# A change to a kernel

A Trainium2 kernel in Tile. Each change is traced through the code before it is run; then its result is given, and at the end why.

## The inputs

From the reference program:

~~~python
D_MODEL = 1024
BATCH = 1
SEQ = 256
DEPTH = 1
ATTN_HEADS = 8
HEAD_DIM = D_MODEL // 16
ATTN_WIDTH = ATTN_HEADS * HEAD_DIM
ROPE_DIM = HEAD_DIM // 4
ROPE_THETA = 500000.0
MOBA_BLOCK = 256
MOBA_TOP_K = 3
QUERY_CHUNK = 64
POOL_WINDOWS = (2, 4, 8, 16)
POOL_GROUPS = len(POOL_WINDOWS)
POOL_WIDTH = D_MODEL // 2
POOL_GROUP_DIM = POOL_WIDTH // POOL_GROUPS
N_BRANCHES = 2
IN_WIDTH = 3 * ATTN_WIDTH + POOL_WIDTH + N_BRANCHES * D_MODEL
D_FF = 2816
CONV_WIDTH = 3
EPS = 1e-6
NEG_INF = -1e30
kernel_name = "hybrid_moba_pool_convffn"
_drawn_inputs = setup_inputs
def setup_inputs(seed: int = 0) -> dict:
    key = jax.random.key(seed)
    ks = jax.random.split(key, 17)
    L = DEPTH
    f32 = jnp.float32
    def nrm(k, shape, scale):
        return jax.random.normal(k, shape, f32) * scale
    return {
        "x": nrm(ks[0], (BATCH, SEQ, D_MODEL), 1.0),
        "norm_mix_g": 1.0 + nrm(ks[1], (L, D_MODEL), 0.02),
        "w_in": nrm(ks[2], (L, D_MODEL, IN_WIDTH), D_MODEL ** -0.5),
        "b_gate": nrm(ks[3], (L, N_BRANCHES * D_MODEL), 0.1),
        "q_norm_g": 1.0 + nrm(ks[4], (L, HEAD_DIM), 0.02),
        "k_norm_g": 1.0 + nrm(ks[5], (L, HEAD_DIM), 0.02),
        "w_pool": nrm(ks[6], (L, POOL_GROUPS, POOL_GROUP_DIM, POOL_GROUP_DIM), POOL_GROUP_DIM ** -0.5),
        "pool_scale": 1.0 + nrm(ks[7], (L, POOL_WIDTH), 0.1),
        "w_branch_attn": nrm(ks[8], (L, ATTN_WIDTH, D_MODEL), ATTN_WIDTH ** -0.5),
        "w_branch_pool": nrm(ks[9], (L, POOL_WIDTH, D_MODEL), POOL_WIDTH ** -0.5),
        "w_out": nrm(ks[10], (L, D_MODEL, D_MODEL), D_MODEL ** -0.5),
        "norm_ffn_g": 1.0 + nrm(ks[11], (L, D_MODEL), 0.02),
        "w_up": nrm(ks[12], (L, D_MODEL, 2 * D_FF), D_MODEL ** -0.5),
        "conv_w": nrm(ks[13], (L, CONV_WIDTH, 2 * D_FF), CONV_WIDTH ** -0.5),
        "conv_b": nrm(ks[14], (L, 2 * D_FF), 0.02),
        "w_down": nrm(ks[15], (L, D_FF, D_MODEL), D_FF ** -0.5),
    }
def setup_inputs(seed=0):
    import zlib
    import numpy as np
    out = dict(_drawn_inputs(seed))
    spreads = {}
    factors = {'norm_mix_g': 4.839,
     'b_gate': 3.091,
     'q_norm_g': 8.0,
     'k_norm_g': 8.0,
     'norm_ffn_g': 4.003,
     'conv_b': 4.211}
    for name, (base, spread) in spreads.items():
        noise = np.random.default_rng([zlib.crc32(name.encode()), seed]).standard_normal(out[name].shape)
        drawn = base * np.exp(spread * noise) if base else spread * noise
        out[name] = __import__('jax').numpy.asarray(drawn.astype(out[name].dtype))
    for name, factor in factors.items():
        out[name] = (out[name] * factor).astype(out[name].dtype)
    return out
~~~

## The kernel

This version passes the check below. Lines that stand in the diff are not repeated here, as marked.

~~~python
from contextlib import ExitStack
import concourse.bass as bass
import concourse.tile as tile
from concourse import mybir
from concourse.masks import make_identity
from concourse._compat import with_exitstack
F32 = mybir.dt.float32
F32R = mybir.dt.float32r
AF = mybir.ActivationFunctionType
ALU = mybir.AluOpType
AX = mybir.AxisListType
P = 128
S = 256
NT = S // P
D = 1024
KD = D // P
H = 8
DH = 64
AW = H * DH
KA = AW // P
PW = 512
NG = 4
WINDOWS = (2, 4, 8, 16)
FF = 2816
KF = FF // P
ROPE = 16
HALF = ROPE // 2
EPS = 1e-6
NEG = -1e30
CH = 2048
C_FFN = 0
C_BG = C_FFN + KD
C_PS = C_BG + 2 * KD
C_CW = C_PS + NG
C_CB = C_CW + 3 * 2 * KF
C_QG = C_CB + 2 * KF
C_KG = C_QG + DH
C_COS = C_KG + DH
# ... lines 39 to 44 stand in the diff
    nc = tc.nc
    const = ctx.enter_context(tc.tile_pool(name="const", bufs=1))
    raw_p = ctx.enter_context(tc.tile_pool(name="raw", bufs=4))
    whi_p = ctx.enter_context(tc.tile_pool(name="whi", bufs=4))
    wlo_p = ctx.enter_context(tc.tile_pool(name="wlo", bufs=4))
# ... lines 50 to 93 stand in the diff
    nc.gpsimd.memset(mask, 0.0)
    nc.gpsimd.affine_select(out=mask[:, 1:3, :], in_=mask[:, 1:3, :], compare_op=ALU.is_ge, fill=NEG,
                            base=0, pattern=[[0, 2], [-1, P]], channel_multiplier=1)
# ... lines 97 to 158 stand in the diff
        ss = tmp.tile([P, H], F32, tag="ss", name=f"ss_{name}{t}")
        nc.vector.tensor_reduce(ss, q2, axis=AX.X, op=ALU.add)
# ... lines 161 to 177 stand in the diff
        flat = qg.rearrange("p h d -> p (h d)")
# ... lines 179 to 196 stand in the diff
        for k in range(KD):
            sl = slice(k * 256 + c * P, k * 256 + (c + 1) * P)
            mm3(ps[:, 0:S], (hi[:, sl], lo[:, sl]), (xhi[:, k, :], xlo[:, k, :]), k == 0, k == KD - 1)
        return ps
    poolh = act.tile([P, NG, S], F32R, tag="poolh", name="poolh")
    pooll = act.tile([P, NG, S], F32R, tag="pooll", name="pooll")
    PAD = 16
    def pool_group(g, ps):
        w = WINDOWS[g]
        u = tmp.tile([P, PAD + S], F32, tag="pu", name=f"pu{g}")
        nc.gpsimd.memset(u[:, 0:PAD], 0.0)
        nc.vector.tensor_tensor(u[:, PAD:], ps[:, 0:S], R1, ALU.mult)
        cur, step = u, 1
        while step < w:
            nxt = tmp.tile([P, PAD + S], F32, tag=f"pw{step % 3}", bufs=2, name=f"pw{g}_{step}")
# ... lines 212 to 247 stand in the diff
        nc.vector.tensor_reduce(mx[:, 1, :], sm[:, :, 0:S], axis=AX.X, op=ALU.max)
        nc.vector.tensor_reduce(mx[:, 0, :], sm[:, :, S:3 * P], axis=AX.X, op=ALU.max)
        nc.vector.tensor_scalar(mx, mx, -(DH ** -0.5), None, op0=ALU.mult)
# ... lines 251 to 269 stand in the diff
            h = 2 * hp + j
            cs = slice(h * DH, (h + 1) * DH)
            nc.tensor.matmul(pov[:, 0, j, :], pT[:, j, S:3 * P], vn[:, 0, cs], start=True, stop=True)
            nc.tensor.matmul(pov[:, 1, j, :], pT[:, j, 0:P], vn[:, 0, cs], start=True, stop=False)
# ... lines 274 to 309 stand in the diff
        for k in range(4):
# ... lines 311 to 406 stand in the diff
def _layout(np, x, norm_mix_g, w_in, b_gate, q_norm_g, k_norm_g, w_pool, pool_scale, w_branch_attn,
            w_branch_pool, w_out, norm_ffn_g, w_up, conv_w, conv_b, w_down):
    def cols(v):
        return v.reshape(-1, P).T
    def every(v):
        return np.broadcast_to(v.reshape(1, -1), (P, v.size))
    w_in = w_in[0]
    wqkv = _tiles(np, w_in[:, :3 * AW], 512).reshape(3, P, 2, CH).transpose(0, 2, 1, 3).reshape(6, P, CH)
    wpg = _tiles(np, w_in[:, 3 * AW:], 256).reshape(-1, P, CH)
    up = w_up[0].reshape(D, 2, KF, P).transpose(0, 2, 1, 3).reshape(D, 2 * FF)
    f = np.float32
    inv = np.power(f(500000.0), -(np.arange(HALF, dtype=f) / f(HALF))).astype(f)
    ang = np.arange(S, dtype=f)[:, None] * inv[None, :]
    cos, sin = np.cos(ang).astype(f), np.sin(ang).astype(f)
    cc = np.concatenate([cos, cos], 1).reshape(NT, P, ROPE).transpose(1, 0, 2).reshape(P, -1)
    ss = np.concatenate([-sin, sin], 1).reshape(NT, P, ROPE).transpose(1, 0, 2).reshape(P, -1)
    par = np.concatenate([cols(norm_ffn_g[0]), cols(b_gate[0]), cols(pool_scale[0]),
                          cols(conv_w[0]), cols(conv_b[0]),
                          every(q_norm_g[0]), every(k_norm_g[0]), cc, ss], axis=1)
    return {
        "xT": x[0].T.reshape(KD, P, S).transpose(1, 0, 2),
        "gmix": cols(norm_mix_g[0]),
        "par": par,
        "wqkv": wqkv,
        "wpg": wpg,
        "wpool": w_pool[0].transpose(1, 0, 2).reshape(P, NG * P),
        "wba": _tiles(np, w_branch_attn[0], 512).reshape(2, P, CH),
        "wbp": _tiles(np, w_branch_pool[0], 512).reshape(2, P, CH),
        "wout": _tiles(np, w_out[0], 256).reshape(4, P, CH),
        "wup": _tiles(np, up, 256).reshape(KF, P, CH),
        "wdn": w_down[0].reshape(KF // 2, 2, P, D).transpose(0, 2, 1, 3).reshape(KF // 2, P, CH),
    }
def kernel(**inputs):
    import numpy as np
    import concourse.bacc as bacc
    from concourse.bass_utils import run_bass_kernel_spmd
    nc = bacc.Bacc("TRN2", target_bir_lowering=False, num_devices=1)
    arrays, args = {}, []
    for name, a in _layout(np, **{k: np.asarray(v) for k, v in inputs.items()}).items():
        a = np.ascontiguousarray(a)
        arrays[f"in_{name}"] = a
        args.append(nc.dram_tensor(f"in_{name}", a.shape, mybir.dt.from_np(a.dtype), kind="ExternalInput").ap())
    args.append(nc.dram_tensor("out_T", (P, KD, S), F32, kind="ExternalOutput").ap())
    with tile.TileContext(nc) as tc:
        hybrid_layer_kernel(tc, *args)
    r = run_bass_kernel_spmd(nc, [arrays], core_ids=[0])
    got = r.results[0]["out_T"]
    return np.ascontiguousarray(got.transpose(2, 1, 0).reshape(1, S, D))
~~~

## The check

Each version is built for the chip and then run in the instruction-level simulator with its race detector on. The run must end, and the outputs must be finite and agree with the reference within bounds. A version can fail by a data race, a semaphore race, a deadlock, NaN or inf, wrong values, a read of memory that it has not written, or a refusal by the build. The simulator fills memory that was never written with NaN and refuses most reads of bytes that still belong to an earlier tile. Tile gives a tile its slot at its first write; tiles of one tag take their slots in the order in which the code first writes them, while other ready work may be reordered; a deadlock over slots is found when the kernel is built. The race detector takes semaphore waits and drains, with what follows from them, as order. Queue order serves between TensorE's matmuls and transposes, except in the row-tile case below; on another engine it does not order a compute instruction's write after an earlier compute instruction's read, whatever the distance. It also counts as data races, when nothing orders them, two engines on one PSUM bank and 32-partition quadrant, reads included; two matmuls from different row tiles of one tiling mode into one bank and quadrant; and two Pool instructions in which different Q7 cores both read or both write the same 16 partitions, the cores being counted from each operand's start partition. A wait on an engine's compute instruction covers its earlier compute instructions. Most reads of SBUF or PSUM bytes last written under another tensor's name are refused, padding included.

## Change 1, to the kernel above

~~~diff
--- before.py
+++ after.py
@@ -39,6 +39,7 @@
 C_SIN = C_COS + NT * ROPE
 C_END = C_SIN + NT * ROPE
 LAG = 3
+WARM = 12
 @with_exitstack
 def hybrid_layer_kernel(ctx: ExitStack, tc: tile.TileContext, xT_d, gmix_d, par_d, wqkv_d, wpg_d,
                         wpool_d, wba_d, wbp_d, wout_d, wup_d, wdn_d, out_d):
@@ -50,44 +51,100 @@
     act = ctx.enter_context(tc.tile_pool(name="act", bufs=1))
     mm = ctx.enter_context(tc.tile_pool(name="mm", bufs=4, space=bass.MemoryType.PSUM))
     ps2 = ctx.enter_context(tc.tile_pool(name="ps2", bufs=2, space=bass.MemoryType.PSUM))
+    mixer = ExitStack()
+    tmp = mixer.enter_context(tc.tile_pool(name="tmp", bufs=2))
     def bank(name):
         return mm.tile([P, 512], F32, tag="mm", name=name)
-    def split(hi, lo, src, scale=None):
+    def high(hi, src, scale=1.0):
+        nc.scalar.activation(hi, src, AF.Copy, scale=scale)
+    def low(lo, hi, src, scale=None):
         if scale is None:
-            nc.scalar.activation(hi, src, AF.Copy)
             nc.vector.tensor_tensor(lo, src, hi.bitcast(F32), ALU.subtract)
         else:
-            nc.scalar.activation(hi, src, AF.Copy, scale=scale)
             nc.vector.scalar_tensor_tensor(lo, src, scale, hi.bitcast(F32), ALU.mult, ALU.subtract)
-    def weights(src, name, parts=1, shape=None, n=CH):
-        raw = raw_p.tile([P, CH], F32, tag="raw", name=f"raw_{name}")
-        hi = whi_p.tile([P, CH], F32R, tag="whi", name=f"hi_{name}")
-        lo = wlo_p.tile([P, CH], F32R, tag="wlo", name=f"lo_{name}")
-        step = n // parts
-        for i in range(parts):
-            sl = slice(i * step, (i + 1) * step)
-            nc.sync.dma_start(out=raw[:, sl], in_=src[:, sl])
-        for i in range(parts):
-            sl = slice(i * step, (i + 1) * step)
-            split(hi[:, sl], lo[:, sl], raw[:, sl])
-        return hi, lo
     def mm3(out, st, mv, start, stop, **kw):
         (sh, sl), (mh, ml) = st, mv
         nc.tensor.matmul(out, sh, mh, start=start, stop=False, **kw)
         nc.tensor.matmul(out, sh, ml, start=False, stop=False, **kw)
         nc.tensor.matmul(out, sl, mh, start=False, stop=stop, **kw)
-    mixer = ExitStack()
-    tmp = mixer.enter_context(tc.tile_pool(name="tmp", bufs=2))
+    order = [("q", wqkv_d[c]) for c in range(2)] + [("k", wqkv_d[2 + c]) for c in range(2)]
+    order += [("v", wqkv_d[4 + c]) for c in range(2)] + [("p", wpg_d[c]) for c in range(2)]
+    order += [("g", wpg_d[2 + c]) for c in range(KD)] + [("pool", wpool_d)]
+    order += [("bp", wbp_d[c]) for c in range(2)] + [("ba", wba_d[c]) for c in range(2)]
+    order += [("o", wout_d[c]) for c in range(4)]
+    for i in range(KF):
+        order.append(("up", wup_d[i]))
+        if i >= LAG and (i - LAG) % 2 == 0:
+            order.append(("dn", wdn_d[(i - LAG) // 2]))
+    order += [("dn", wdn_d[c]) for c in range((KF - LAG + 1) // 2, KF // 2)]
+    raws, his, los = {}, {}, {}
+    loaded = [0]
+    def load(parts=1, between=None):
+        c = loaded[0]
+        if c == len(order):
+            return
+        loaded[0] += 1
+        name, src = order[c]
+        n = src.shape[-1]
+        raws[c] = raw_p.tile([P, CH], F32, tag="raw", name=f"raw_{name}{c}")
+        cuts = [i * n // parts for i in range(parts + 1)] if isinstance(parts, int) else parts
+        for i in range(len(cuts) - 1):
+            if between:
+                between(i)
+            nc.sync.dma_start(out=raws[c][:, cuts[i]:cuts[i + 1]], in_=src[:, cuts[i]:cuts[i + 1]])
+    pieces = []
+    for c, (name, src) in enumerate(order):
+        n, parts = src.shape[-1], 4 if name == "q" else 2 if src.shape[-1] == CH else 1
+        pieces += [(c, slice(i * n // parts, (i + 1) * n // parts), i == 0, i == parts - 1) for i in range(parts)]
+    at = [0, 0]
+    def next_high():
+        if at[0] < len(pieces):
+            c, sl, first, _ = pieces[at[0]]
+            at[0] += 1
+            if first:
+                his[c] = whi_p.tile([P, CH], F32R, tag="whi", name=f"hi_{order[c][0]}{c}")
+                los[c] = wlo_p.tile([P, CH], F32R, tag="wlo", name=f"lo_{order[c][0]}{c}")
+            high(his[c][:, sl], raws[c][:, sl])
+    def next_low():
+        if at[1] < at[0]:
+            c, sl, _, last = pieces[at[1]]
+            at[1] += 1
+            low(los[c][:, sl], his[c][:, sl], raws[c][:, sl])
+            if last:
+                load()
+    def ahead():
+        next_high()
+        next_low()
+    used = [0]
+    def chunk(name):
+        c = used[0]
+        used[0] += 1
+        assert order[c][0] == name and all(p[0] > c for p in pieces[at[1]:]), (name, order[c][0])
+        return his[c], los[c]
+    ones = const.tile([P, P], F32, name="ones")
+    nc.vector.memset(ones, 1.0)
     gmix = const.tile([P, KD], F32, name="gmix")
     nc.scalar.dma_start(out=gmix, in_=gmix_d)
     xT = act.tile([P, KD, S], F32, name="xT")
     xhi = act.tile([P, KD, S], F32R, tag="xhi", name="xhi")
     xlo = act.tile([P, KD, S], F32R, tag="xlo", name="xlo")
     par = const.tile([P, C_END], F32, name="par")
+    scrap = const.tile([P, 1], F32, name="scrap")
+    nc.scalar.activation(scrap, ones[:, 0:1], AF.Copy)
+    XC = ([0, 512, 1024, 2048], [0, 1024, 2048])
+    for c in range(2):
+        def with_x(i):
+            sl = slice(4 * c + XC[c][i] // 512, 4 * c + XC[c][i + 1] // 512)
+            nc.sync.dma_start(out=xT[:, sl, :], in_=xT_d[:, sl, :])
+        load(XC[c], with_x)
+    nc.scalar.dma_start(out=par, in_=par_d)
+    load(2)
+    load()
+    warm = bank("ps_warm")
+    for i in range(WARM):
+        nc.tensor.matmul(warm[:, 0:P], ones, ones, start=True, stop=True)
     ident = const.tile([P, P], F32, name="ident")
     make_identity(nc, ident)
-    ones = const.tile([P, P], F32, name="ones")
-    nc.gpsimd.memset(ones, 1.0)
     mhalf = const.tile([P, H], F32, name="mhalf")
     nc.gpsimd.memset(mhalf, -0.5)
     mask = const.tile([P, 3, P], F32, name="mask")
@@ -97,62 +154,54 @@
     rcnt = const.tile([P, 16], F32, name="rcnt")
     nc.gpsimd.iota(rcnt, pattern=[[1, 16]], base=1, channel_multiplier=0,
                    allow_small_or_imprecise_dtypes=True)
+    ssum = tmp.tile([P, S], F32, tag="ssum", bufs=1, name="ssum")
+    for k in range(KD):
+        high(xhi[:, k, :], xT[:, k, :], gmix[:, k:k + 1])
+        low(xlo[:, k, :], xhi[:, k, :], xT[:, k, :], gmix[:, k:k + 1])
+        ahead()
+        if k == 0:
+            nc.gpsimd.tensor_tensor(ssum, xT[:, 0, :], xT[:, 0, :], ALU.mult)
+        else:
+            s1 = tmp.tile([P, S], F32, tag="pl", name=f"s1_{k}")
+            nc.gpsimd.tensor_tensor(s1, xT[:, k, :], xT[:, k, :], ALU.mult)
+            nc.gpsimd.tensor_tensor(ssum, ssum, s1, ALU.add)
     nc.vector.reciprocal(rcnt, rcnt)
-    raws = []
-    for c in range(2):
-        raw = raw_p.tile([P, CH], F32, tag="raw", name=f"raw_q{c}")
-        raws.append(raw)
-        for h in range(2):
-            k = 4 * c + 2 * h
-            nc.sync.dma_start(out=xT[:, k:k + 2, :], in_=xT_d[:, k:k + 2, :])
-            nc.sync.dma_start(out=raw[:, h * 1024:(h + 1) * 1024], in_=wqkv_d[c, :, h * 1024:(h + 1) * 1024])
-    nc.scalar.dma_start(out=par, in_=par_d)
-    wq = []
-    for c in range(2):
-        hi = whi_p.tile([P, CH], F32R, tag="whi", name=f"hi_q{c}")
-        lo = wlo_p.tile([P, CH], F32R, tag="wlo", name=f"lo_q{c}")
-        for h in range(4):
-            k = 4 * c + h
-            split(xhi[:, k, :], xlo[:, k, :], xT[:, k, :], gmix[:, k:k + 1])
-            sl = slice(h * 512, (h + 1) * 512)
-            split(hi[:, sl], lo[:, sl], raws[c][:, sl])
-        wq.append((hi, lo))
-    sq = act.tile([P, 2 * KD, S], F32, tag="gates", name="sq")
-    nc.scalar.activation(sq[:, 0:KD], xT, AF.Square)
-    for n in (4, 2, 1):
-        nc.gpsimd.tensor_tensor(sq[:, 0:n], sq[:, 0:n], sq[:, n:2 * n], ALU.add)
     R1 = const.tile([P, S], F32, name="R1")
-    rtok = const.tile([P, NT], F32, name="rtok")
-    def statistics(ss, rtok, R, name):
-        pr = bank(f"ps_{name}")
+    rtok1 = const.tile([P, NT], F32, name="rtok1")
+    R2 = const.tile([P, S], F32, name="R2")
+    rtok2 = const.tile([P, NT], F32, name="rtok2")
+    diag = const.tile([P, NT, P], F32, name="diag")
+    def token_rms(pr, ss, rtok, name):
         for t in range(NT):
             nc.tensor.matmul(pr[:, t:t + 1], ss[:, t * P:(t + 1) * P], ones[:, 0:1], start=True, stop=True)
         v = const.tile([P, NT], F32, name=f"var_{name}")
         nc.vector.tensor_scalar(v, pr[:, 0:NT], 1.0 / D, EPS, op0=ALU.mult, op1=ALU.add)
         nc.gpsimd.tensor_tensor(rtok, v, mhalf[:, 0:NT], ALU.pow)
-        diag = const.tile([P, NT, P], F32, name=f"diag_{name}")
         for t in range(NT):
             nc.vector.tensor_scalar(diag[:, t, :], ident, rtok[:, t:t + 1], None, op0=ALU.mult)
-        pb = bank(f"ps_{name}b")
-        nc.tensor.matmul(pb[:, 0:S], ones, diag.rearrange("p t c -> p (t c)"), start=True, stop=True)
-        nc.vector.tensor_copy(R, pb[:, 0:S])
+    def spread_rms(pb, R):
+        nc.tensor.matmul(pb, ones, diag.rearrange("p t c -> p (t c)"), start=True, stop=True)
+        nc.vector.tensor_copy(R, pb)
     qkT = act.tile([P, 2, KA, S], F32, tag="qk", name="qkT")
     qT, kT = qkT[:, 0], qkT[:, 1]
     vn = act.tile([P, 2 * NT, AW], F32, tag="v", name="vn")
-    def project(w, name):
+    def project(name, hook):
         pt = [bank(f"ps_{name}{t}") for t in range(NT)]
         for k in range(KD):
-            hi, lo = w[k // 4]
+            if k % 4 == 0:
+                hi, lo = chunk(name)
             sl = slice((k % 4) * 512, (k % 4 + 1) * 512)
             for t in range(NT):
                 ts = slice(t * P, (t + 1) * P)
                 mm3(pt[t], (xhi[:, k, ts], xlo[:, k, ts]), (hi[:, sl], lo[:, sl]), k == 0, k == KD - 1)
+            hook(k)
         return pt
-    def norm_rope(pt, t, gcol, dst, name):
-        r = rtok[:, t:t + 1]
+    def norm_evacuate(pt, t, gcol, name):
+        r = rtok1[:, t:t + 1]
         g = par[:, None, gcol:gcol + DH].to_broadcast([P, H, DH])
         p3 = pt.rearrange("p (h d) -> p h d", d=DH)
-        qg = tmp.tile([P, H, DH], F32, tag="qg", name=f"qg_{name}{t}")
+        qg = tmp.tile([P, 2, 3 * P], F32, tag="big", bufs=4, name=f"qg_{name}{t}")
+        qg = qg.rearrange("p a b -> p (a b)")[:, 0:AW].rearrange("p (h d) -> p h d", d=DH)
         q2 = tmp.tile([P, H, DH], F32, tag="q2", bufs=1, name=f"q2_{name}{t}")
         nc.scalar.activation(q2, p3, AF.Square, scale=r)
         nc.vector.scalar_tensor_tensor(qg, p3, r, g, ALU.mult, ALU.mult)
@@ -161,17 +210,17 @@
         nc.vector.tensor_scalar(ss, ss, 1.0 / DH, EPS, op0=ALU.mult, op1=ALU.add)
         rh = tmp.tile([P, H], F32, tag="rh", name=f"rh_{name}{t}")
         nc.gpsimd.tensor_tensor(rh, ss, mhalf[:, 0:H], ALU.pow)
-        nc.vector.tensor_tensor(qg, qg, rh[:, :, None].to_broadcast([P, H, DH]), ALU.mult)
+        nc.gpsimd.tensor_tensor(qg, qg, rh[:, :, None].to_broadcast([P, H, DH]), ALU.mult)
         cos = par[:, None, C_COS + t * ROPE:C_COS + (t + 1) * ROPE].to_broadcast([P, H, ROPE])
         sin = par[:, None, C_SIN + t * ROPE:C_SIN + (t + 1) * ROPE]
         ta = tmp.tile([P, H, ROPE], F32, tag="ropea", name=f"ra_{name}{t}")
         tb = tmp.tile([P, H, ROPE], F32, tag="ropeb", name=f"rb_{name}{t}")
-        nc.vector.tensor_tensor(ta, qg[:, :, 0:ROPE], cos, ALU.mult)
-        nc.vector.tensor_tensor(tb[:, :, 0:HALF], qg[:, :, HALF:ROPE],
+        nc.gpsimd.tensor_tensor(ta, qg[:, :, 0:ROPE], cos, ALU.mult)
+        nc.gpsimd.tensor_tensor(tb[:, :, 0:HALF], qg[:, :, HALF:ROPE],
                                 sin[:, :, 0:HALF].to_broadcast([P, H, HALF]), ALU.mult)
-        nc.vector.tensor_tensor(tb[:, :, HALF:ROPE], qg[:, :, 0:HALF],
+        nc.gpsimd.tensor_tensor(tb[:, :, HALF:ROPE], qg[:, :, 0:HALF],
                                 sin[:, :, HALF:ROPE].to_broadcast([P, H, HALF]), ALU.mult)
-        nc.vector.tensor_tensor(qg[:, :, 0:ROPE], ta, tb, ALU.add)
+        nc.gpsimd.tensor_tensor(qg[:, :, 0:ROPE], ta, tb, ALU.add)
         return qg
     def to_heads(qg, t, dst, name):
         pq = bank(f"ps_t{name}{t}")
@@ -179,18 +228,45 @@
         for j in range(KA):
             nc.tensor.transpose(pq[:, j * P:(j + 1) * P], flat[:, j * P:(j + 1) * P], ident)
         nc.scalar.activation(dst[:, :, t * P:(t + 1) * P], pq.rearrange("p (j c) -> p j c", c=P), AF.Copy)
-    ptq = project(wq, "q")
-    statistics(sq[:, 0], rtok, R1, "n1")
-    wk = [weights(wqkv_d[2 + c], f"k{c}", parts=2) for c in range(2)]
-    qg = [norm_rope(ptq[t], t, C_QG, qT, "q") for t in range(NT)]
-    ptk = project(wk, "k")
-    wv = [weights(wqkv_d[4 + c], f"v{c}") for c in range(2)]
+    def on_q(k):
+        if k in (1, 3):
+            next_high()
+            if k == 3:
+                next_low()
+        elif k % 2 == 1:
+            ahead()
+    def on_k(k):
+        if k == 0:
+            stat.append(ps2.tile([P, 2, 512], F32, tag="ps2", name="ps_n1"))
+            token_rms(stat[0][:, 0, :], ssum, rtok1, "n1")
+            for t in range(NT):
+                qg.append(norm_evacuate(ptq[t], t, C_QG, "q"))
+        if k % 2 == 1:
+            ahead()
+        if k == 5:
+            spread_rms(stat[0][:, 1, 0:S], R1)
+    def on_v(k):
+        if k % 2 == 1:
+            ahead()
+        if k == 1:
+            for t in range(NT):
+                kg.append(norm_evacuate(ptk[t], t, C_KG, "k"))
+    qg, kg, stat = [], [], []
+    ptq = project("q", on_q)
+    ptk = project("k", on_k)
+    ptv = project("v", on_v)
+    for t in range(NT):
+        nc.scalar.activation(vn[:, t, :], ptv[t], AF.Copy, scale=rtok1[:, t:t + 1])
     for t in range(NT):
         to_heads(qg[t], t, qT, "q")
-    kg = [norm_rope(ptk[t], t, C_KG, kT, "k") for t in range(NT)]
-    ptv = project(wv, "v")
-    for t in range(NT):
-        nc.scalar.activation(vn[:, t, :], ptv[t], AF.Copy, scale=rtok[:, t:t + 1])
+    due = {}
+    clock = [0]
+    def later(n, fn, *args):
+        due.setdefault(clock[0] + n, []).append((fn, args))
+    def tick():
+        clock[0] += 1
+        for fn, args in due.pop(clock[0], []):
+            fn(*args)
     def feature_tile(w, c, name):
         hi, lo = w
         ps = bank(f"ps_{name}")
@@ -212,36 +288,36 @@
             nc.gpsimd.tensor_copy(nxt[:, 0:step], cur[:, 0:step])
             nc.gpsimd.tensor_tensor(nxt[:, step:], cur[:, step:], cur[:, 0:PAD + S - step], ALU.add)
             cur, step = nxt, 2 * step
+        later(2, pool_mean, g, u, cur)
+    def pool_mean(g, u, cur):
+        w = WINDOWS[g]
         pl = tmp.tile([P, S], F32, tag="pl", name=f"pl{g}")
         nc.vector.scalar_tensor_tensor(pl, cur[:, PAD:], 1.0 / w, u[:, PAD:], ALU.mult, ALU.subtract)
         fix = tmp.tile([P, 16], F32, tag="fix", name=f"fix{g}")
         nc.vector.tensor_tensor(fix[:, 0:w - 1], cur[:, PAD:PAD + w - 1], rcnt[:, 0:w - 1], ALU.mult)
         nc.vector.tensor_tensor(pl[:, 0:w - 1], fix[:, 0:w - 1], u[:, PAD:PAD + w - 1], ALU.subtract)
-        split(poolh[:, g, :], pooll[:, g, :], pl)
+        high(poolh[:, g, :], pl)
+        later(1, low, pooll[:, g, :], poolh[:, g, :], pl)
     for b in range(2):
-        w = weights(wpg_d[b], f"p{b}")
+        w = chunk("p")
         for c in range(2):
-            pool_group(2 * b + c, feature_tile(w, c, f"u{b}{c}"))
+            ps = feature_tile(w, c, f"u{b}{c}")
+            tick()
+            ahead()
+            pool_group(2 * b + c, ps)
         if b == 0:
             for t in range(NT):
                 to_heads(kg[t], t, kT, "k")
-    gates = act.tile([P, 2 * KD, S], F32, tag="gates", name="gates")
-    def gate_block(b):
-        w = weights(wpg_d[2 + b], f"g{b}")
-        for c in range(2):
-            f = 2 * b + c
-            ps = feature_tile(w, c, f"g{b}{c}")
-            nc.vector.tensor_tensor(gates[:, f, :], ps[:, 0:S], R1, ALU.mult)
     ath = act.tile([P, KA, S], F32R, tag="ath", name="ath")
     atl = act.tile([P, KA, S], F32R, tag="atl", name="atl")
-    last_exp = []
+    gates = act.tile([P, 2 * KD, S], F32, name="gates")
     def scores(hp):
         ps = ps2.tile([P, 2, 512], F32, tag="ps2", name=f"ps_s{hp}")
         for j in range(2):
             rows = slice(j * DH, (j + 1) * DH)
             nc.tensor.matmul(ps[:, j, 0:S], qT[rows, hp, P:S], kT[rows, hp, :], start=True, stop=True)
             nc.tensor.matmul(ps[:, j, S:S + P], qT[rows, hp, 0:P], kT[rows, hp, 0:P], start=True, stop=True)
-        sm = tmp.tile([P, 2, 3 * P], F32, tag="sm", name=f"sm{hp}")
+        sm = tmp.tile([P, 2, 3 * P], F32, tag="big", bufs=4, name=f"sm{hp}")
         nc.vector.tensor_tensor(sm, ps[:, :, 0:3 * P],
                                 mask.rearrange("p a b -> p (a b)")[:, None, :].to_broadcast([P, 2, 3 * P]), ALU.add)
         mx = tmp.tile([P, 2, 2], F32, tag="mx", name=f"mx{hp}")
@@ -251,19 +327,20 @@
         sums = tmp.tile([P, 2, 2], F32, tag="sums", name=f"sums{hp}")
         for j in range(2):
             for t, cols in ((1, slice(0, S)), (0, slice(S, 3 * P))):
-                e = nc.scalar.activation(sm[:, j, cols], sm[:, j, cols], AF.Exp, bias=mx[:, t, j:j + 1],
-                                         scale=DH ** -0.5, accum_out=sums[:, t, j:j + 1])
-        last_exp.append(e)
-        rs = tmp.tile([P, 2, 2], F32, tag="rs", name=f"rs{hp}")
-        nc.vector.reciprocal(rs, sums)
-        return sm, rs
-    def values(hp, sm, rs):
+                nc.scalar.activation(sm[:, j, cols], sm[:, j, cols], AF.Exp, bias=mx[:, t, j:j + 1],
+                                     scale=DH ** -0.5, accum_out=sums[:, t, j:j + 1])
+        later(2, weigh, hp, sm, sums)
+    def weigh(hp, sm, sums):
         pp = ps2.tile([P, 2, 512], F32, tag="ps2", name=f"ps_p{hp}")
         for j in range(2):
             for b in range(3):
                 nc.tensor.transpose(pp[:, j, b * P:(b + 1) * P], sm[:, j, b * P:(b + 1) * P], ident)
-        pT = tmp.tile([P, 2, 3 * P], F32, tag="pT", name=f"pT{hp}")
+        rs = tmp.tile([P, 2, 2], F32, tag="rs", name=f"rs{hp}")
+        nc.vector.reciprocal(rs, sums)
+        pT = tmp.tile([P, 2, 3 * P], F32, tag="big", bufs=4, name=f"pT{hp}")
         nc.scalar.activation(pT, pp[:, :, 0:3 * P], AF.Copy)
+        later(1, values, hp, pT, rs)
+    def values(hp, pT, rs):
         po = bank(f"ps_o{hp}")
         pov = po[:, 0:2 * P].rearrange("p (t j d) -> p t j d", t=2, j=2)
         for j in range(2):
@@ -274,36 +351,41 @@
             nc.tensor.matmul(pov[:, 1, j, :], pT[:, j, P:S], vn[:, 1, cs], start=False, stop=True)
         an = tmp.tile([P, 2, 2, DH], F32, tag="an", name=f"an{hp}")
         nc.vector.tensor_tensor(an, pov, rs[:, :, :, None].to_broadcast([P, 2, 2, DH]), ALU.mult)
-        return an
+        later(1, heads_out, hp, an)
     def heads_out(hp, an):
         pa = bank(f"ps_a{hp}")
         for t in range(NT):
             nc.tensor.transpose(pa[:, t * P:(t + 1) * P], an[:, t].rearrange("p j d -> p (j d)"), ident)
-        split(ath[:, hp, :], atl[:, hp, :], pa[:, 0:S])
-    sc, an = {}, {}
-    for step in range(KA + 2):
-        if step < KA:
-            sc[step] = scores(step)
-        gate_block(step) if step < KD else None
-        if 1 <= step <= KA:
-            an[step - 1] = values(step - 1, *sc[step - 1])
-        if 2 <= step <= KA + 1:
-            heads_out(step - 2, an[step - 2])
-    for b in range(KA + 2, KD):
-        gate_block(b)
-    with tc.issue_after(last_exp[-1].ins):
-        for f in range(2 * KD):
+        high(ath[:, hp, :], pa[:, 0:S])
+        low(atl[:, hp, :], ath[:, hp, :], pa[:, 0:S])
+    def sigmoids(*fs):
+        for f in fs:
             nc.scalar.activation(gates[:, f, :], gates[:, f, :], AF.Sigmoid, bias=par[:, C_BG + f:C_BG + f + 1])
-    wph, wpl = weights(wpool_d, "wpool", n=NG * P)
+    GORDER = list(range(KD // 2, KD)) + list(range(KD // 2))
+    for n in range(2 * KD):
+        if n % 4 == 0:
+            scores(n // 4)
+        b, c = n // 2, n % 2
+        if c == 0:
+            w = chunk("g")
+        ps = feature_tile(w, c, f"g{n}")
+        tick()
+        ahead()
+        nc.vector.tensor_tensor(gates[:, n, :], ps[:, 0:S], R1, ALU.mult)
+        if n == 2 * KD - 2:
+            sigmoids(*range(KD, n + 1))
+    sigmoids(2 * KD - 1)
+    wph, wpl = chunk("pool")
+    pm = [bank(f"ps_m{i}") for i in range(2)]
     for g in range(NG):
-        ps = bank(f"ps_m{g}")
         sl = slice(g * P, (g + 1) * P)
-        mm3(ps[:, 0:S], (wph[:, sl], wpl[:, sl]), (poolh[:, g, :], pooll[:, g, :]), True, True)
-        split(poolh[:, g, :], pooll[:, g, :], ps[:, 0:S], par[:, C_PS + g:C_PS + g + 1])
-    mixer.close()
-    tmp = ctx.enter_context(tc.tile_pool(name="ffn", bufs=2))
-    mh = act.tile([P, KD, S], F32R, tag="qk", name="mh")
-    ml = act.tile([P, KD, S], F32R, tag="v", name="ml")
+        o = pm[g // 2][:, (g % 2) * S:(g % 2 + 1) * S]
+        mm3(o, (wph[:, sl], wpl[:, sl]), (poolh[:, g, :], pooll[:, g, :]), True, True)
+    for g in range(NG):
+        o = pm[g // 2][:, (g % 2) * S:(g % 2 + 1) * S]
+        high(poolh[:, g, :], o, par[:, C_PS + g:C_PS + g + 1])
+        low(pooll[:, g, :], poolh[:, g, :], o, par[:, C_PS + g:C_PS + g + 1])
+    ahead()
     def branch(src, oph, opl, j, w):
         hi, lo = w
         ps = bank(f"ps_b{src}{j}")
@@ -311,96 +393,161 @@
             sl = slice(k * 512 + (j % 4) * P, k * 512 + (j % 4 + 1) * P)
             mm3(ps[:, 0:S], (hi[:, sl], lo[:, sl]), (oph[:, k, :], opl[:, k, :]), k == 0, k == 3)
         return ps
-    for c in range(2):
-        w = weights(wbp_d[c], f"bp{c}")
-        for j in range(4 * c, 4 * c + 4):
-            ps = branch("p", poolh, pooll, j, w)
-            nc.vector.tensor_tensor(gates[:, KD + j, :], ps[:, 0:S], gates[:, KD + j, :], ALU.mult)
-    for c in range(2):
-        w = weights(wba_d[c], f"ba{c}")
-        for j in range(4 * c, 4 * c + 4):
-            ps = branch("a", ath, atl, j, w)
-            nc.vector.tensor_tensor(gates[:, j, :], ps[:, 0:S], gates[:, j, :], ALU.mult)
-            nc.vector.tensor_tensor(gates[:, j, :], gates[:, j, :], gates[:, KD + j, :], ALU.add)
-            split(mh[:, j, :], ml[:, j, :], gates[:, j, :])
+    for j in range(KD):
+        if j % 4 == 0:
+            w = chunk("bp")
+        ps = branch("p", poolh, pooll, j, w)
+        if j % 2 == 1:
+            tick()
+            ahead()
+        sigmoids(j)
+        nc.vector.tensor_tensor(gates[:, KD + j, :], ps[:, 0:S], gates[:, KD + j, :], ALU.mult)
+    mixer.close()
+    tmp = ctx.enter_context(tc.tile_pool(name="ffn", bufs=2))
+    mh = act.tile([P, KD, S], F32R, tag="qk", name="mh")
+    ml = act.tile([P, KD, S], F32R, tag="v", name="ml")
+    pend = []
+    for j in range(KD):
+        if j % 4 == 0:
+            w = chunk("ba")
+        ps = branch("a", ath, atl, j, w)
+        if j % 2 == 1:
+            ahead()
+        nc.vector.tensor_tensor(gates[:, j, :], ps[:, 0:S], gates[:, j, :], ALU.mult)
+        nc.gpsimd.tensor_tensor(gates[:, j, :], gates[:, j, :], gates[:, KD + j, :], ALU.add)
+        high(mh[:, j, :], gates[:, j, :])
+        if j:
+            low(ml[:, j - 1, :], mh[:, j - 1, :], gates[:, j - 1, :])
+    low(ml[:, KD - 1, :], mh[:, KD - 1, :], gates[:, KD - 1, :])
     hhi = act.tile([P, KD, S], F32R, tag="xhi", name="hhi")
     hlo = act.tile([P, KD, S], F32R, tag="xlo", name="hlo")
     ss2 = tmp.tile([P, S], F32, tag="ss2", bufs=1, name="ss2")
-    def paired(w, opers, name):
+    def tile_part(w, opers, c, ps, ks):
         hi, lo = w
         oph, opl = opers
-        ps = [bank(f"ps_{name}{c}") for c in range(2)]
-        for ks in (range(KD - 1), range(KD - 1, KD)):
+        for k in ks:
+            sl = slice(k * 256 + c * P, k * 256 + (c + 1) * P)
+            mm3(ps[:, 0:S], (hi[:, sl], lo[:, sl]), (oph[:, k, :], opl[:, k, :]), k == 0, k == KD - 1)
+    def residual(j, ps):
+        nc.vector.tensor_tensor(xT[:, j, :], ps[:, 0:S], xT[:, j, :], ALU.add)
+        high(hhi[:, j, :], xT[:, j, :], par[:, C_FFN + j:C_FFN + j + 1])
+        s2 = tmp.tile([P, S], F32, tag="s2", name=f"s2_{j}")
+        nc.scalar.activation(s2, xT[:, j, :], AF.Square)
+        if j == 0:
+            nc.gpsimd.tensor_copy(ss2, s2)
+        else:
+            nc.gpsimd.tensor_tensor(ss2, ss2, s2, ALU.add)
+        low(hlo[:, j, :], hhi[:, j, :], xT[:, j, :], par[:, C_FFN + j:C_FFN + j + 1])
+    for b in range(4):
+        w = chunk("o")
+        ps = [bank(f"ps_out{b}{c}") for c in range(2)]
+        if b == 0:
+            for ks in (range(KD - 1), range(KD - 1, KD)):
+                for c in range(2):
+                    tile_part(w, (mh, ml), c, ps[c], ks)
+            ahead()
+            residual(0, ps[0])
+            ahead()
+            residual(1, ps[1])
+        else:
             for c in range(2):
-                for k in ks:
-                    sl = slice(k * 256 + c * P, k * 256 + (c + 1) * P)
-                    mm3(ps[c][:, 0:S], (hi[:, sl], lo[:, sl]), (oph[:, k, :], opl[:, k, :]),
-                        k == 0, k == KD - 1)
-        return ps
-    for b in range(4):
-        w = weights(wout_d[b], f"o{b}")
-        ps = paired(w, (mh, ml), f"o{b}")
-        for c in range(2):
-            j = 2 * b + c
-            nc.vector.tensor_tensor(xT[:, j, :], ps[c][:, 0:S], xT[:, j, :], ALU.add)
-            split(hhi[:, j, :], hlo[:, j, :], xT[:, j, :], par[:, C_FFN + j:C_FFN + j + 1])
-            s2 = tmp.tile([P, S], F32, tag="s2", name=f"s2_{j}")
-            nc.scalar.activation(s2, xT[:, j, :], AF.Square)
-            if j == 0:
-                nc.gpsimd.tensor_copy(ss2, s2)
-            else:
-                nc.gpsimd.tensor_tensor(ss2, ss2, s2, ALU.add)
-    R2 = const.tile([P, S], F32, name="R2")
-    rtok2 = const.tile([P, NT], F32, name="rtok2")
-    acc = [ps2.tile([P, 2, 512], F32, tag="ps2", name=f"ps_d{i}") for i in range(2)]
+                tile_part(w, (mh, ml), c, ps[c], range(KD))
+                ahead()
+                residual(2 * b + c, ps[c])
     acch, accl = {}, {}
-    def conv(ps, f, name):
+    def taps(u, f, c):
+        cw = [par[:, C_CW + j * 2 * KF + f:C_CW + j * 2 * KF + f + 1] for j in range(3)]
+        nc.vector.scalar_tensor_tensor(c[:, 1:S], u[:, 0:S - 1], cw[1], c[:, 1:S], ALU.mult, ALU.add)
+        nc.vector.scalar_tensor_tensor(c[:, 2:S], u[:, 0:S - 2], cw[0], c[:, 2:S], ALU.mult, ALU.add)
+    def normed(ps, f, name):
         u = tmp.tile([P, S], F32, tag="u", bufs=3, name=f"u_{name}")
         nc.vector.tensor_tensor(u, ps[:, 0:S], R2, ALU.mult)
-        cw = [par[:, C_CW + j * 2 * KF + f:C_CW + j * 2 * KF + f + 1] for j in range(3)]
-        cb = par[:, C_CB + f:C_CB + f + 1]
         c = tmp.tile([P, S], F32, tag="cv", bufs=4, name=f"c_{name}")
-        nc.scalar.activation(c, u, AF.Identity, scale=cw[2], bias=cb)
-        nc.vector.scalar_tensor_tensor(c[:, 1:S], u[:, 0:S - 1], cw[1], c[:, 1:S], ALU.mult, ALU.add)
-        nc.vector.scalar_tensor_tensor(c[:, 2:S], u[:, 0:S - 2], cw[0], c[:, 2:S], ALU.mult, ALU.add)
-        return c
-    def up(i):
-        w = weights(wup_d[i], f"up{i}")
-        ps = paired(w, (hhi, hlo), f"up{i}")
-        if i == 0:
-            statistics(ss2, rtok2, R2, "n2")
-        cg = conv(ps[0], i, f"g{i}")
-        cv = conv(ps[1], KF + i, f"v{i}")
-        nc.scalar.activation(cg, cg, AF.Silu)
-        nc.vector.tensor_tensor(cv, cg, cv, ALU.mult)
-        ah = tmp.tile([P, S], F32R, tag="ah", bufs=LAG + 2, name=f"ah{i}")
-        al = tmp.tile([P, S], F32R, tag="al", bufs=LAG + 2, name=f"al{i}")
-        split(ah, al, cv)
-        acch[i], accl[i] = ah, al
+        cw = par[:, C_CW + 2 * 2 * KF + f:C_CW + 2 * 2 * KF + f + 1]
+        nc.scalar.activation(c, u, AF.Identity, scale=cw, bias=par[:, C_CB + f:C_CB + f + 1])
+        return u, c
+    def gate_part(i, ps):
+        return normed(ps, i, f"g{i}")
+    def gate_done(i, uc):
+        taps(uc[0], i, uc[1])
+        nc.scalar.activation(uc[1], uc[1], AF.Silu)
+    def value_done(i, g, uc):
+        taps(uc[0], KF + i, uc[1])
+        nc.vector.tensor_tensor(uc[1], g[1], uc[1], ALU.mult)
+        acch[i] = tmp.tile([P, S], F32R, tag="ah", bufs=LAG + 2, name=f"ah{i}")
+        accl[i] = tmp.tile([P, S], F32R, tag="al", bufs=LAG + 2, name=f"al{i}")
+        high(acch[i], uc[1])
+        return uc[1]
+    acc = []
     wd = {}
-    def down(i):
-        if i % 2 == 0:
-            wd[i // 2] = weights(wdn_d[i // 2], f"dn{i // 2}")
+    def down(i, ms):
+        if i % 2 == 0 and i // 2 not in wd:
+            wd[i // 2] = chunk("dn")
         hi, lo = wd[i // 2]
-        for m in range(KD):
+        for m in ms:
             sl = slice((i % 2) * D + m * P, (i % 2) * D + (m + 1) * P)
-            (sh, s_l), (a, b) = (hi[:, sl], lo[:, sl]), (acch[i], accl[i])
             o = acc[m // 4][:, (m // 2) % 2, (m % 2) * S:(m % 2 + 1) * S]
             first = i == 0 and m % 2 == 0
-            last = i == KF - 1
-            nc.tensor.matmul(o, sh, a, start=first, stop=False, skip_group_check=True)
-            nc.tensor.matmul(o, sh, b, start=False, stop=False, skip_group_check=True)
-            nc.tensor.matmul(o, s_l, a, start=False, stop=last, skip_group_check=True)
-    for i in range(KF + LAG):
-        if i < KF:
-            up(i)
+            nc.tensor.matmul(o, hi[:, sl], acch[i], start=first, stop=False, skip_group_check=True)
+            nc.tensor.matmul(o, hi[:, sl], accl[i], start=False, stop=False, skip_group_check=True)
+            nc.tensor.matmul(o, lo[:, sl], acch[i], start=False, stop=i == KF - 1, skip_group_check=True)
+    def finish(i, act_i):
+        low(accl[i], acch[i], act_i)
+    w0 = chunk("up")
+    ps0 = [bank(f"ps_up0{c}") for c in range(2)]
+    for ks in (range(KD - 1), range(KD - 1, KD)):
+        for c in range(2):
+            tile_part(w0, (hhi, hlo), c, ps0[c], ks)
+    ahead()
+    ahead()
+    stat = ps2.tile([P, 2, 512], F32, tag="ps2", name="ps_n2")
+    token_rms(stat[:, 0, :], ss2, rtok2, "n2")
+    w1 = chunk("up")
+    ps1 = [bank(f"ps_up1{c}") for c in range(2)]
+    tile_part(w1, (hhi, hlo), 0, ps1[0], range(KD))
+    spread_rms(stat[:, 1, 0:S], R2)
+    ug = gate_part(0, ps0[0])
+    uv = normed(ps0[1], KF, "v0")
+    gate_done(0, ug)
+    done = value_done(0, ug, uv)
+    ahead()
+    for i in range(1, KF):
+        if i > 1:
+            w1 = chunk("up")
+            ps1 = [bank(f"ps_up{i}{c}") for c in range(2)]
+            tile_part(w1, (hhi, hlo), 0, ps1[0], range(KD))
+            ahead()
+        finish(i - 1, done)
+        ug = gate_part(i, ps1[0])
+        tile_part(w1, (hhi, hlo), 1, ps1[1], range(KD))
+        ahead()
+        gate_done(i, ug)
+        uv = normed(ps1[1], KF + i, f"v{i}")
         if i >= LAG:
-            down(i - LAG)
+            if i == LAG:
+                acc += [ps2.tile([P, 2, 512], F32, tag="ps2", name=f"ps_d{n}") for n in range(2)]
+            down(i - LAG, range(KD))
+            ahead()
+        done = value_done(i, ug, uv)
+    finish(KF - 1, done)
+    for i in range(KF - LAG, KF - 2):
+        down(i, range(KD))
+        ahead()
+        ahead()
     for b in range(4):
+        for i in (KF - 2, KF - 1):
+            down(i, (2 * b, 2 * b + 1))
         o = tmp.tile([P, 2, S], F32, tag="o", bufs=2, name=f"o{b}")
         nc.vector.tensor_tensor(o, acc[b // 2][:, b % 2, :].rearrange("p (a s) -> p a s", a=2),
                                 xT[:, 2 * b:2 * b + 2, :], ALU.add)
         nc.sync.dma_start(out=out_d[:, 2 * b:2 * b + 2, :], in_=o)
+    last = {}
+    for i in nc.cur_bb.bb.instructions:
+        if i.engine in last:
+            tc.add_manual_dep(i, last[i.engine].name,
+                              mybir.DependencyInfo(mybir.DependencyClass.NoSync, mybir.DependencyReason.DATA),
+                              reason="program order")
+        last[i.engine] = i
 def _tiles(np, w, cols):
     k, n = w.shape
     return w.reshape(k // P, P, n // cols, cols).transpose(2, 1, 0, 3)
~~~

### Trace

1. Hunks in order.
   - `WARM = 12` is added.
   - `split` becomes `high` (ACT) and `low` (DVE). `weights` becomes `order`, `pieces`, `load`, `ahead` and `chunk`, over tags raw, whi and wlo (4 slots each).
   - `ones` moves to DVE. `scrap` and `ps_warm` are new.
   - The square sum moves to Pool in `ssum`, with its products `s1` in tag "pl".
   - `token_rms` and `spread_rms` use a ps2 tile, and `diag` is shared.
   - qg, sm and pT share tag "big" with 4 slots. The rope arithmetic moves to Pool.
   - The hooks `on_q`, `on_k`, `on_v` and the `later`/`tick` clock are added.
   - Two pool results go to each bank (`pm`). Sigmoids are spread out. The FFN is re-staged.
   - A NoSync chain ties each engine to code order.

2. Input loads. For `XC[0]` the pieces 0..512, 512..1024 and 1024..2048 bring xT blocks 0:1, 1:2 and 2:4. For `XC[1]` they bring 4:6 and 6:8. All eight blocks and both q chunks are written, and `c` is read while its own trip runs. k0 and k1 follow, so `loaded` is 4. `load()` runs at the last low of chunk c and brings chunk c+4, so the raw slot has just been finished in code order.

3. Does the `chunk` assertion hold, and does every whi claim follow the last use of chunk c-4? Under the chain, a claim placed too early could close a cycle. Counts are written (high, low).
   - The x loop makes 8 `ahead` calls: (8,8), with q0 and q1 complete.
   - q: k=1 gives (9,8), k=3 (10,9), k=5 (11,10), k=7 (12,11). k0 ends at piece 10, so `chunk("k")` holds.
   - k: k=1 gives (13,12) and claims v0 in q0's slot, which is finished. k=5 gives (15,14) and claims v1 in q1's slot. It ends at (16,15).
   - v: it ends at (20,19). p0 and p1 take the slots of k0 and k1.
   - Pool loop: (24,23). g0 and g1 take the slots of v0 and v1.

4. Gate loop. n=0 gives (25,24), with g2 in p0's slot. n=4 claims g4 in g0's slot, last used at n=1. n=12 claims pool (chunk 16) in g4's slot. n=13 claims bp0 in g5's slot, last used at n=11. n=15 claims bp1 in g6's slot, used at n=12 and 13. The loop ends at (40,39). Pool ends at piece 37, so its chunk holds. One more `ahead` gives (41,40).
   - bp loop: j=1 claims ba0 in g7's slot, j=5 claims ba1 in pool's. It ends at (45,44).
   - ba loop: o0 and o1 take the slots of bp0 and bp1, giving (49,48).
   - Output loop: (57,56). up0 claims o0's slot at b=2, and up1 claims o1's at b=3.

5. FFN trips. After up0, two calls give (59,58), and up1 ends at 57. The call before the loop and the one in i=1 give (61,60).
   - i=2 claims dn0 (chunk 29) in up0's slot and ends at (63,62).
   - i=3 claims up4, then `down(0)` takes dn0, whose end is 63, with low at 64. The trip ends at (66,65).
   - i=5 starts at (69,68) and claims chunk 33 in dn0's slot, after `down(1)` at i=4.
   - Each two trips make 6 calls for 6 pieces. i=21 starts at (117,116) and claims dn10 in dn8's slot, last read by `down(17)` at i=20. `down(18)` takes chunk 56, ending at 117, with low at 118. The call after it finishes piece 119, and `down(20)` takes dn10.
   The order up3, dn0, up4, up5, dn1 matches the uses, so neither the assertion nor a weight slot fails.

6. PSUM slots. mm has 4 and ps2 has 2 double banks, 8 banks in all. Warm, q0, q1 and k0 fill mm. k1 takes warm's slot, which has no reader. v0 and v1 need q0 and q1, whose readers are in `on_k(0)`. k0 and k1 are read in `on_v(1)`, before the next banks. At i=1 ps0[0], ps0[1] and ps1[0] are live, and ps1[1] makes 4. `acc` takes both ps2 slots at i=3, after `spread_rms` has read `stat`. No claim waits on later code.

7. The clock. Pool trip g registers `pool_mean` two ticks on, so u0 is read at trip 2's tick, before u2's memset. For g=3 the first pw1 is finished once step 2 has read it. The step-4 pw1 takes that slot while g=2's result holds the other, and pw2 at step 8 takes the slot of g=2's step-2 tile. In "pl", clock 5 runs `pool_mean` 2 before low 1, but low 0 ran at clock 4, so one of two slots is free. `scores(0)` at clock 4 puts `weigh` at n=1, `values` at n=2 and `heads_out` at n=3. The last set ends at n=15, so `due` is empty before `mixer.close()`.

8. Tag "big": the two qg and two kg tiles fill 4 slots. The q transposes precede the pool loop and the k transposes end its first trip, both before sm0. After that one sm or one pT is live at a time. In the FFN, `value_done(i)` follows `down(i-3)`, so ah and al hold three of five slots. cv peaks below four and u below three.

9. Do two groups in one `pm` bank harm each other? Group 1's start clears written-bits over the bank, but group 0 has had its three matmuls and data stays, as the Trainium skill's PSUM page says. `down` starts only at `m % 2 == 0` of i=0, so the odd half finds clear bits and overwrites. The last pairs add 20 and 21 to each block before it is read.

10. Values. `ssum` is block 0's square plus seven more, over D. Sigmoid n=8..14 runs after the write of gates[14], 15 follows, and 0..7 come in the bp loop, before their use in ba. `GORDER` is unused. `accl[i-1]` is written by `finish` at trip i and first read at trip i+2.

11. Operand rules. The moved Pool arithmetic reads qg, rh, ta, tb, par, gates, ssum, s1 and xT, all SBUF, starting at partition 0, so each Q7 core keeps its own 16 partitions. `low` has at most one PSUM input. `ones` is written by DVE before `scrap` and the warm matmuls. The half-used vn is read only in rows 0 and 1. The two head row tiles in `scores` write different banks.

12. Space. qg, sm and pT shrink from 16 KiB to 12, one diag goes (1 KiB), and ssum adds 1 KiB. The total falls.

13. The chain. Edges run from each instruction to its predecessor on that engine. Steps 2 to 8 show the slot claims counted there resting on earlier code, so for those such edges add no cycle. Could a NoSync edge displace a real wait between neighbours, such as the Pool rope operations? The printed lines show an added edge and no removal. How the builder merges two edges for one pair is not shown.

14. Weighing. No fault was found. The riskiest accesses are the whi claims under fixed order, such as bp1 at n=15 in g6's slot, closed by `feature_tile` at n=13 being that chunk's last use. What remains is how the builder treats the manual edges. The forecast is a pass.

Verdict before the run: it passes the check (chance of passing: 82 in 100).

### Result

The version passed the check.

## Why change 1 passed

A near version deadlocked:

~~~text
DeadlockException: Deadlock detected!
Tile q2_k1_413 (needed by I-414, InstActivation from kernel.py::205) is waiting for a slot of tag 'q2' of pool 'tmp' (bufs=1); all of that tag's slots are held by q2_k0_397.
Tile qg_k0_396 (needed by I-399, InstTensorScalarPtr from kernel.py::206) is waiting for a slot of tag 'qg' of pool 'tmp' (bufs=2); all of that tag's slots are held by qg_q0_284, qg_q1_300.
Tile raw_g10_458 (needed by I-459, InstDMACopy from kernel.py::94) is waiting for a slot of tag 'raw' of pool 'raw' (bufs=4); all of that tag's slots are held by raw_g8_358, raw_g9_394, raw_p6_252, raw_p7_326.
[cut]
~~~

From that version to this one:

~~~diff
--- before.py
+++ after.py
@@ -201,5 +201,6 @@
         g = par[:, None, gcol:gcol + DH].to_broadcast([P, H, DH])
         p3 = pt.rearrange("p (h d) -> p h d", d=DH)
-        qg = tmp.tile([P, H, DH], F32, tag="qg", name=f"qg_{name}{t}")
+        qg = tmp.tile([P, 2, 3 * P], F32, tag="big", bufs=4, name=f"qg_{name}{t}")
+        qg = qg.rearrange("p a b -> p (a b)")[:, 0:AW].rearrange("p (h d) -> p h d", d=DH)
         q2 = tmp.tile([P, H, DH], F32, tag="q2", bufs=1, name=f"q2_{name}{t}")
         nc.scalar.activation(q2, p3, AF.Square, scale=r)
@@ -317,5 +318,5 @@
             nc.tensor.matmul(ps[:, j, 0:S], qT[rows, hp, P:S], kT[rows, hp, :], start=True, stop=True)
             nc.tensor.matmul(ps[:, j, S:S + P], qT[rows, hp, 0:P], kT[rows, hp, 0:P], start=True, stop=True)
-        sm = tmp.tile([P, 2, 3 * P], F32, tag="sm", name=f"sm{hp}")
+        sm = tmp.tile([P, 2, 3 * P], F32, tag="big", bufs=4, name=f"sm{hp}")
         nc.vector.tensor_tensor(sm, ps[:, :, 0:3 * P],
                                 mask.rearrange("p a b -> p (a b)")[:, None, :].to_broadcast([P, 2, 3 * P]), ALU.add)
@@ -337,5 +338,5 @@
         rs = tmp.tile([P, 2, 2], F32, tag="rs", name=f"rs{hp}")
         nc.vector.reciprocal(rs, sums)
-        pT = tmp.tile([P, 2, 3 * P], F32, tag="pT", name=f"pT{hp}")
+        pT = tmp.tile([P, 2, 3 * P], F32, tag="big", bufs=4, name=f"pT{hp}")
         nc.scalar.activation(pT, pp[:, :, 0:3 * P], AF.Copy)
         later(1, values, hp, pT, rs)
~~~

The tightest place is the k evacuation. `on_v` writes both kg tiles at `k == 1`, while the first readers that free the q tiles, `to_heads(qg[t], t, qT, "q")`, come after `project("v", on_v)`. So, counted in code order, four tiles, qg_q0, qg_q1, qg_k0 and qg_k1, are live together.

The line that holds it is `tag="big", bufs=4`. The near version used tag "qg" with the pool's `bufs=2`. Its message says qg_k0_396 waits while the slots "are held by qg_q0_284, qg_q1_300".

The `reason="program order"` chain closes the cycle, likely as follows. The q transposes that would free the q tiles need an mm bank, and all four are then held by k0, k1, v0 and v1. One reader of the k0 bank is the blocked qg_k0 write. On ACT the reads of v0 and v1 stand behind q2_k1, which also reads k1. q2_k1 waits for q2_k0's slot, and the DVE reduction that frees that slot stands behind the blocked write. So the q2 wait is likely part of the cycle. The raw wait is likely downstream, since the lows that free p6 and p7 sit behind the same blocked write.

Sharing the four slots with sm and pT is safe. The q transposes precede the pool loop, the k transposes end its `b == 0` trip, and sm0 is written only in the gate loop. There pT is written only after the transposes have read sm, so the two do not overlap.

The deciding rule, that a tile gets its slot at first write and a slot cycle is found at build, comes from the stated check and the message.

The trace in hindsight. The forecast was right. Step 8 decided it: it counted two qg and two kg tiles in four slots and placed their transposes before sm0. It did not spell out that two slots would close a cycle, which the near run shows. Recounting the piece pairs, the clock and the 16 to 12 KiB change gives the same numbers. Step 13 left open how the builder treats the manual edges; the pass settles that they add no deadlock and no race the simulator sees in this version. It settles nothing about a chip.

To carry over. When a change fixes program order per engine and moves evacuations ahead of the reads that free earlier tiles, count the live tiles of each tag at every first write against its `bufs`.
